# A change to a kernel

A Trainium2 kernel in raw Bass. Each change is traced through the code before it is run; then its result is given, and at the end why.

## The inputs

From the reference program:

~~~python
D_MODEL = 1024
BATCH = 1
SEQ = 256
DEPTH = 1
EPS = 1e-5
NEG_INF = -1e30
A_HEADS = 8
A_HEAD_DIM = 64
A_WIDTH = A_HEADS * A_HEAD_DIM
A_PATTERNS = ((128, 1), (512, 4), (2048, 16))
A_QBLOCK = 64
B_HEADS = 8
B_NOPE = 64
B_ROPE = 32
B_V = 64
B_WIDTH = B_HEADS * B_V
Q_LORA = 256
KV_LORA = 128
ROPE_THETA = 10000.0
B_QBLOCK = 128
OFF_QA = 0
OFF_KA = OFF_QA + A_WIDTH
OFF_VA = OFF_KA + A_WIDTH
OFF_CQ = OFF_VA + A_WIDTH
OFF_CKV = OFF_CQ + Q_LORA
OFF_KR = OFF_CKV + KV_LORA
OFF_GA = OFF_KR + B_ROPE
OFF_GB = OFF_GA + D_MODEL
IN_COLS = OFF_GB + D_MODEL
N_EXPERTS = 32
TOP_K = 4
D_EXPERT = D_MODEL
SWIGLU_LIMIT = 7.0
SWIGLU_ALPHA = 1.702
MOE_BLOCK = 256
kernel_name = "hybrid_dilated_mla_moe_encoder"
_drawn_inputs = setup_inputs
def setup_inputs(seed: int = 0) -> dict:
    key = jax.random.key(seed)
    ks = jax.random.split(key, 20)
    n = jax.random.normal
    f = jnp.float32
    return {
        "x": n(ks[0], (BATCH, SEQ, D_MODEL), f),
        "norm1_g": 1.0 + 0.02 * n(ks[1], (DEPTH, D_MODEL), f),
        "w_in": n(ks[2], (DEPTH, D_MODEL, IN_COLS), f) * D_MODEL ** -0.5,
        "q_a_norm_g": 1.0 + 0.02 * n(ks[3], (DEPTH, Q_LORA), f),
        "kv_a_norm_g": 1.0 + 0.02 * n(ks[4], (DEPTH, KV_LORA), f),
        "w_uq": n(ks[5], (DEPTH, Q_LORA, B_HEADS, B_NOPE + B_ROPE), f) * Q_LORA ** -0.5,
        "w_uk": n(ks[6], (DEPTH, KV_LORA, B_HEADS, B_NOPE), f) * KV_LORA ** -0.5,
        "w_uv": n(ks[7], (DEPTH, KV_LORA, B_HEADS, B_V), f) * KV_LORA ** -0.5,
        "w_a_out": n(ks[8], (DEPTH, A_WIDTH, D_MODEL), f) * A_WIDTH ** -0.5,
        "w_b_out": n(ks[9], (DEPTH, B_WIDTH, D_MODEL), f) * B_WIDTH ** -0.5,
        "w_o": n(ks[10], (DEPTH, D_MODEL, D_MODEL), f) * D_MODEL ** -0.5,
        "norm2_g": 1.0 + 0.02 * n(ks[11], (DEPTH, D_MODEL), f),
        "w_router": n(ks[12], (DEPTH, D_MODEL, N_EXPERTS), f) * D_MODEL ** -0.5,
        "b_router": 0.01 * n(ks[13], (DEPTH, N_EXPERTS), f),
        "w_gate_up": n(ks[14], (DEPTH, N_EXPERTS, D_MODEL, 2 * D_EXPERT), f) * D_MODEL ** -0.5,
        "b_gate_up": 0.02 * n(ks[15], (DEPTH, N_EXPERTS, 2 * D_EXPERT), f),
        "w_down": n(ks[16], (DEPTH, N_EXPERTS, D_EXPERT, D_MODEL), f) * D_EXPERT ** -0.5,
        "b_down": 0.02 * n(ks[17], (DEPTH, N_EXPERTS, D_MODEL), f),
        "final_g": 1.0 + 0.02 * n(ks[18], (D_MODEL,), f),
    }
def setup_inputs(seed=0):
    import zlib
    import numpy as np
    out = dict(_drawn_inputs(seed))
    spreads = {}
    factors = {'q_a_norm_g': 8.0,
     'kv_a_norm_g': 5.21,
     'b_gate_up': 5.153,
     'b_down': 24.136,
     'final_g': 24.584,
     'norm2_g': 3.252,
     'b_router': 4.075}
    for name, (base, spread) in spreads.items():
        noise = np.random.default_rng([zlib.crc32(name.encode()), seed]).standard_normal(out[name].shape)
        drawn = base * np.exp(spread * noise) if base else spread * noise
        out[name] = __import__('jax').numpy.asarray(drawn.astype(out[name].dtype))
    for name, factor in factors.items():
        out[name] = (out[name] * factor).astype(out[name].dtype)
    return out
~~~

## The kernel

This version passes the check below. Parts that the changes do not touch are left out, as marked.

~~~python
import math
from contextlib import ExitStack
import numpy as np
import concourse.bass as bass
from concourse import mybir
F32 = mybir.dt.float32
I32 = mybir.dt.int32
ALU = mybir.AluOpType
ACT = mybir.ActivationFunctionType
AX_X = mybir.AxisListType.X
P = 128
D = 1024
SEQ = 256
TT = SEQ // P
KT = D // P
EPS = 1e-5
HEADS = 8
HD = 64
AW = HEADS * HD
NOPE, ROPE = 64, 32
# ... lines 21 to 26 left out
SCALE_B = QK_B ** -0.5
# ... lines 28 to 30 left out
E = 32
# ... lines 32 to 34 left out
CAP = 64
ROUNDS = SEQ // CAP
BANK = 512
SLOT = 2048
RING = 24
LATE = 16
COLS = 20
FRONT = [("latent", 2), ("qk", 4), ("v", 2), ("uq", 1), ("uk", 1), ("uv", 1), ("gates", 8), ("out", 4), ("wo", 4)]
# ... lines 43 to 45 left out
N_FRONT = sum(n for _, n in FRONT)
UP_SLOTS = KT
DOWN_SLOTS = KT // 2
PER_EXPERT = UP_SLOTS + DOWN_SLOTS
PAIR = RING // PER_EXPERT
SPAN = 4
TURNS = E // PAIR
# ... lines 53 to 63 left out
    before = (p[:, None] < p[None, :]).astype(np.float32)
# ... lines 65 to 72 left out
    at, place = 0, {}
# ... lines 74 to 76 left out
    return np.concatenate([a.astype(np.float32) for a in parts.values()], 1), place
def rows_of(w, per):
    k, n = w.shape[0] // P, w.shape[1]
    return w.reshape(k // per, per, P, n).transpose(0, 2, 1, 3).reshape(k // per, P, per * n)
def pack_front(w_in, w_uq, w_uk, w_uv, w_a_out, w_b_out, w_o):
    slots = list(rows_of(w_in[:, OFF_LATENT:OFF_GATES], 4)) + list(rows_of(w_in[:, 0:2 * AW], 2))
    slots += list(rows_of(w_in[:, 2 * AW:3 * AW], 4))
    slots += list(rows_of(w_uq.reshape(Q_RANK, -1), 2)) + [w_uk.reshape(KV_RANK, -1), w_uv.reshape(KV_RANK, -1)]
    for g in range(8):
        slots += list(rows_of(w_in[:, OFF_GATES + g * 2 * P:OFF_GATES + (g + 1) * 2 * P], KT))
    for half in range(2):
        for w in (w_a_out, w_b_out):
            slots += list(rows_of(w[:, half * BANK:(half + 1) * BANK], 4))
    slots += list(rows_of(w_o, 2))
    packed = np.zeros((len(slots), P, SLOT), np.float32)
    for n, a in enumerate(slots):
        packed[n, :, :a.shape[1]] = a
    return packed
def pack_columns(x, *norms):
    packed = np.zeros((P, COLS + KT * SEQ), np.float32)
    at = 0
    for g in norms:
        packed[:, at:at + len(g) // P] = g.reshape(-1, P).T
        at += len(g) // P
    packed[:, COLS:] = x.T.reshape(KT, P, SEQ).transpose(1, 0, 2).reshape(P, -1)
    return packed
def pack_experts(w_gate_up, w_down):
# ... lines 104 to 111 stand in the diff
    with ExitStack() as ctx:
        def sb(name, shape, dt=F32):
            return ctx.enter_context(nc.sbuf_tensor(name, shape, dt))
        def sem(name):
            return ctx.enter_context(nc.semaphore(name))
        ring = sb("ring", [P, RING, SLOT])
# ... lines 118 to 120 left out
        sums = sb("sums", [P, 16])
# ... lines 122 to 133 left out
        flat = ring.rearrange("p s n -> p (s n)")
        def view(area, at, *shape):
            at += late[area][0] * SLOT
# ... lines 137 to 166 left out
        x2 = held(0, TT, D)
# ... lines 168 to 171 left out
        sig, y_e = (held(4096 + n * BANK, BANK) for n in range(2))
        actT, act_v = gate_c, up_c
# ... lines 174 to 176 left out
        gatedT = held(5888, 2, TT, P)
# ... lines 178 to 186 left out
        gf = flat[:, PER_EXPERT * SLOT:PER_EXPERT * SLOT + D]
        final = shaped(flat[:, (PER_EXPERT + 1) * SLOT:(PER_EXPERT + 2) * SLOT], TT, D)
# ... lines 189 to 194 left out
        slots, before, ones, fold = (cst(n) for n in ("slots", "before", "ones", "fold"))
        ps = ctx.enter_context(nc.psum_tensor("ps", [P, 8, BANK], F32))
        GATE, UP, Y, MIX, SUM = 0, 1, 2, 3, 4
# ... lines 198 to 201 left out
        s_bias, s_gf = sem("bias_loaded"), sem("final_g_loaded")
        opened = sem("sums_opened")
        loaded = [sem(f"slot_loaded{s}") for s in range(RING)]
        grouped = [sem(f"group_loaded{g}") for g in range(RING // SPAN)]
        freed = sem("ring_freed")
        squares, power, ms = sem("squares"), sem("power"), sem("mean_squares")
# ... lines 208 to 232 left out
        gT_done, gT_ready, up_done, clamped, sig_ready = (sem(n) for n in ("gatedT_done", "gatedT_ready", "up_done", "clamped", "sig_ready"))
        act_ready, actT_done, actT_ready, y_ready = (sem(n) for n in ("act_ready", "actT_done", "actT_ready", "y_ready"))
        first_banks = sem("first_banks_done")
        clamped2, raised, scattered = sem("clamped_up"), sem("raised"), sem("scattered")
        v_loaded, v_pick, v_gathered, v_xT, v_gTd, v_gT = (sem("over_" + n) for n in (
# ... lines 238 to 245 stand in the diff
        out_rows = out[0].rearrange("(t p) d -> p t d", p=P)
        up_rows = up_units.rearrange("s p n -> p s n")
        down_rows = down_units.rearrange("s p n -> p s n")
        front_rows = front_slots.rearrange("s p n -> p s n")
        def slot(n, *shape):
            return shaped(ring[:, n % LATE, 0:int(np.prod(shape))], *shape)
        def front_loads(at):
            return len(range(at, N_FRONT, LATE)) if at < LATE else 0
# ... lines 254 to 259 left out
        def fine(turn, at):
            return turn in (0, 1, TURNS - 1) or turn == TURNS - 2 and at % 2 == 0
        block = ctx.enter_context(nc.Block())
        @block.sync
        def _(sp):
            widths = {"latent": 4 * LATENT, "uq": 2 * HEADS * QK_B, "uk": HEADS * NOPE, "uv": HEADS * HD}
            front = []
            for name, count in FRONT:
                w = widths.get(name, SLOT)
                for n in range(FIRST[name], FIRST[name] + count):
                    front.append((ring[:, n % LATE, 0:w], front_rows[:, n, 0:w]))
# ... lines 271 to 273 left out
            def latent_half(n, half, signal):
                a, z = half * 2 * LATENT, (half + 1) * 2 * LATENT
                sp.dma_start(front[n][0][:, a:z], front[n][1][:, a:z]).then_inc(signal, 16)
# ... lines 277 to 285 left out
            sp.dma_start(const[:, :], table[:, 0:fixed_width]).then_inc(s_ident, 16)
            for n, (dst, src) in enumerate(front):
# ... lines 288 to 291 left out
                sp.dma_start(dst, src).then_inc(loaded[n % LATE], 16)
                if n == FIRST["qk"]:
                    sp.dma_start(tables, table[:, fixed_width:front_width]).then_inc(s_const, 16)
                if n == FIRST["qk"] + 3:
                    sp.dma_start(bias_tables, table[:, front_width:table_width]).then_inc(s_tab, 16)
# ... lines 297 to 299 left out
            def unit(i, g):
                u, j = divmod(g, PER_EXPERT // SPAN)
                if j < UP_SLOTS // SPAN:
                    return up_rows[:, bass.ds(i * (PAIR * UP_SLOTS // SPAN) + (u * UP_SLOTS // SPAN + j), 1), :]
                return down_rows[:, bass.ds(i * (PAIR * DOWN_SLOTS // SPAN) + (u * DOWN_SLOTS // SPAN + j - UP_SLOTS // SPAN), 1), :]
            def expert_load(i, at):
                g, part = divmod(at, SPAN)
                sp.dma_start(ring[:, at:at + 1, :], unit(i, g)[:, :, part * SLOT:(part + 1) * SLOT]).then_inc(loaded[at], 16)
            def after_front(ats):
                for at in ats:
                    sp.wait_ge(freed, max(range(at, N_FRONT, LATE)) + 1)
                    expert_load(0, at)
            def half_load(i, half, to, signal):
                sp.dma_start(to, unit(i, 0)[:, :, half * F:(half + 1) * F]).then_inc(signal, 16)
# ... lines 314 to 317 left out
            sp.wait_ge(freed, max(range(0, N_FRONT, LATE)) + 1)
# ... lines 319 to 335 left out
            def group_load(i, g):
                sp.wait_ge(freed, i * RING + (N_FRONT - RING + SPAN * (g + 1)))
                sp.dma_start(ring[:, SPAN * g:SPAN * (g + 1), :], unit(i, g)).then_inc(grouped[g], 16)
            def fine_load(i, at):
                sp.wait_ge(freed, i * RING + (N_FRONT - RING + at + 1))
                expert_load(i, at)
            sp.wait_ge(freed, N_FRONT + 1)
            half_load(1, 1, ring[:, 0:1, F:2 * F], loaded[0])
            order = (*range(UP_SLOTS), *range(PER_EXPERT, PER_EXPERT + UP_SLOTS), *range(UP_SLOTS, PER_EXPERT), *range(PER_EXPERT + UP_SLOTS, RING))
            for n in range(1, RING):
                sp.wait_ge(freed, N_FRONT + n + 1)
                expert_load(1, order[n])
            with sp.Fori(2, TURNS - 2) as i:
                for g in range(RING // SPAN):
                    group_load(i, g)
            for at in range(0, RING, 2):
# ... lines 352 to 363 stand in the diff
            sp.wait_ge(over_ready, 1)
            any_over = sp.value_load(over[0:1, ROUNDS * E:ROUNDS * E + 1])
            with sp.If(any_over > 0):
                done = sp.alloc_register("over_done_sp")
                sp.reg_mov(done, 0)
                with sp.Fori(1, ROUNDS) as r:
                    with sp.Fori(0, E) as e:
                        need = sp.value_load(over[0:1, bass.ds(r * E + e, 1)])
                        with sp.If(need > 0):
                            k = sp.snap(done)
                            row, low = sp.snap(e * (UP_SLOTS // SPAN)), sp.snap(e * (DOWN_SLOTS // SPAN))
                            sp.reg_add(done, done, 1)
                            sp.wait_ge(scattered, k + 1)
                            for j in range(UP_SLOTS // SPAN):
                                sp.dma_start(ring[:, SPAN * j:SPAN * (j + 1), :], up_rows[:, bass.ds(row + j, 1), :]).then_inc(v_loaded, 16)
                            for j in range(DOWN_SLOTS // SPAN):
                                at = UP_SLOTS + SPAN * j
# ... lines 381 to 390 stand in the diff
            pool.memset(eps[:, :], -0.5).then_inc(zeroed, 1)
            pool.memset(all_ones, 1.0).then_inc(ones_set, 1)
            pool.wait_ge(zeroed, 1)
            for t in range(TT):
                pool.wait_ge(ms, t + 1)
                pool.tensor_tensor(sums[:, 2 + t:3 + t], sums[:, 2 + t:3 + t], eps[:, 0:1], ALU.pow).then_inc(power, 1)
            pool.wait_ge(ms, 3)
            pool.tensor_tensor(sums[:, 8:12], sums[:, 8:12], eps[:, 0:4], ALU.pow).then_inc(power, 1)
            steps = 0
            def turn(rows, a, b, heads):
                nonlocal steps
                half = ROPE // 2
# ... lines 403 to 406 left out
                pool.tensor_tensor(a, rows, c, ALU.mult).then_inc(pool_step, 1)
                pool.tensor_tensor(b, rows, s, ALU.mult).then_inc(pool_step, 1)
                steps += 2
                pool.wait_ge(pool_step, steps)
                if heads:
                    pool.tensor_tensor(rows[:, :, :, 0:half], a[:, :, :, 0:half], b[:, :, :, half:ROPE], ALU.add)
                    return pool.tensor_tensor(rows[:, :, :, half:ROPE], a[:, :, :, half:ROPE], b[:, :, :, 0:half], ALU.add)
                pool.tensor_tensor(rows[:, :, 0:half], a[:, :, 0:half], b[:, :, half:ROPE], ALU.add)
                return pool.tensor_tensor(rows[:, :, half:ROPE], a[:, :, half:ROPE], b[:, :, 0:half], ALU.add)
# ... lines 416 to 422 left out
            for k in range(HEADS):
                if k >= 2:
                    pool.wait_ge(max_ready, k - 1)
                pool.tensor_scalar(bias_a[:, k % 2, :], dist, -2.0 ** (-8.0 * (k + 1) / HEADS), None, ALU.mult).then_inc(pool_step, 1)
# ... lines 427 to 432 left out
            pool.memset(y_e, 0.0).then_inc(cleared, 1)
# ... lines 434 to 436 left out
            for n in range(2 * TT):
                t = n % TT
                pool.wait_ge(ms, 4 + n)
                pool.tensor_tensor(sums[:, 2 + t:3 + t], sums[:, 2 + t:3 + t], eps[:, 0:1], ALU.pow).then_inc(power, 1)
# ... lines 441 to 444 left out
        def _(act):
            act.wait_ge(zeroed, 1)
            act.activation(warm[:, 0:1], eps[:, 0:1], ACT.Square)
            for t in range(TT):
                act.wait_ge(s_x[t], 16)
                act.activation(squared[:, t, 0:BANK], xrow[:, t, 0:BANK], ACT.Square, scale=D ** -0.5,
                               accum_out=sums[:, 12 + 2 * t:13 + 2 * t]).then_inc(squares, 1)
            for t in range(TT):
                act.wait_ge(freed, through("latent"))
                act.activation(cn[:, t, 0:Q_RANK], ps[:, 4 + t, 0:Q_RANK], ACT.Square, accum_out=sums[:, 4 + t:5 + t])
                act.activation(cn[:, t, Q_RANK:], ps[:, 4 + t, Q_RANK:Q_RANK + KV_RANK], ACT.Square,
                               accum_out=sums[:, 6 + t:7 + t]).then_inc(lat_sq, 1)
# ... lines 457 to 460 left out
            def exps(k):
                act.wait_ge(max_ready, k + 1)
                for t in range(TT):
                    src, scale = (probs[:, k % 2, t, :], 1.0) if k < HEADS else (ps[:, k % 2, t * SEQ:(t + 1) * SEQ], SCALE_B)
                    last = act.activation(probs[:, k % 2, t, :], src, ACT.Exp, bias=soft[:, k % 2, t:t + 1], scale=scale,
                                          accum_out=soft[:, k % 2, 2 + t:3 + t])
                last.then_inc(exp_done, 1)
            def take_probsT(k):
                act.wait_ge(pT_ps, k + 1)
                act.activation(probsT[:, k % 2], ps[:, 2 + k % 2, :].rearrange("p (a b) -> p a b", a=TT), ACT.Copy).then_inc(pT_ready, 1)
# ... lines 471 to 476 left out
            for p in range(HEADS // 2):
# ... lines 478 to 482 left out
                if p < 2:
                    act.wait_ge(*((uq_half, 1), (freed, through("uq")))[p])
                    act.activation(qb[:, p, 0:5 * QK_B], ps[:, 6, 0:5 * QK_B], ACT.Copy)
                    act.activation(qb[:, p, 5 * QK_B:], ps[:, 7, 0:3 * QK_B], ACT.Copy).then_inc(qb_ready, 1)
# ... lines 487 to 494 left out
            for p in range(HEADS // 2):
                act.wait_ge(bT_ps, 2 * p + 1)
                act.activation(qTb[0:QK_B, 2 * p:2 * p + 2, :], ps[0:QK_B, 4 + (2 * p + 2) % 4, :].rearrange("p (a b) -> p a b", a=2),
                               ACT.Copy).then_inc(bq_ready, 1)
# ... lines 499 to 504 left out
            for q in range(4):
                act.dma_start(up_bias[q * E:(q + 1) * E, :], b_gate_up[0][:, q * BANK:(q + 1) * BANK]).then_inc(s_bias, 16)
            act.wait_ge(freed, through("gates"))
            act.dma_start(x2, x_rows).then_inc(s_xagain, 16)
            act.wait_ge(cleared, 1)
            for n in range(2):
                act.dma_start(y_e[n * CAP:n * CAP + E, :], b_down[0][:, n * BANK:(n + 1) * BANK]).then_inc(down_bias_in, 16)
# ... lines 512 to 514 left out
            def x2_square(t, n):
                act.wait_ge(x2_ready, (1, 2, 3, 5)[2 * t + n])
                act.activation(ps[:, SUM + 2 * t + n, :], x2[:, t, n * BANK:(n + 1) * BANK], ACT.Square, scale=D ** -0.5,
                               accum_out=sums[:, 4 + 2 * t + n:5 + 2 * t + n]).then_inc(x2_sq, 1)
# ... lines 519 to 524 left out
            act.activation(x2T[:, 4:8, :], ps[:, 1, :].rearrange("p (a b) -> p a b", a=4), ACT.Copy).then_inc(x2T_a, 1)
# ... lines 526 to 533 left out
            for t in range(TT):
                act.wait_ge(top_ready, t + 1)
                last = act.activation(expo[:, t, :], logits[:, t, 0:E], ACT.Exp, bias=sums[:, 12 + t:13 + t])
            last.then_inc(expo_ready, 1)
            act.activation(warm[:, 1:2], eps[:, 0:1], ACT.Sigmoid)
            def take_gatedT(b, bank=MIX):
                return act.activation(gatedT[:, b].rearrange("p a b -> p (a b)"), ps[:, bank, 0:TT * P], ACT.Copy)
            act.wait_ge(first_ps, 1)
            take_gatedT(1, Y).then_inc(y_ready, 1)
            def first_pair():
                for u in range(PAIR):
                    act.wait_ge(gT_done, u + 1)
                    take_gatedT(u).then_inc(gT_ready, 1)
                    act.wait_ge(clamped, u + 1)
                    act.activation(sig, gate_c, ACT.Sigmoid, scale=ALPHA).then_inc(sig_ready, 1)
                act.wait_ge(freed, N_FRONT + PAIR * UP_SLOTS + DOWN_SLOTS)
# ... lines 550 to 555 stand in the diff
                    take_gatedT(u).then_inc(gT_ready, 1)
                    act.wait_ge(clamped, E - PAIR + u + 1)
# ... lines 558 to 565 stand in the diff
                    if isinstance(i, int) and (e < PAIR or e >= E - PAIR):
                        continue
                    act.wait_ge(gT_done, e + 1)
                    take_gatedT(u % 2).then_inc(gT_ready, 1)
                    act.wait_ge(clamped, e + 1)
                    act.activation(sig, gate_c, ACT.Sigmoid, scale=ALPHA).then_inc(sig_ready, 1)
                    act.wait_ge(freed, i * (UNROLL * PER_EXPERT) + (N_FRONT + (u + 1) * PER_EXPERT))
                    act.activation(y_e, ps[:, Y, :], ACT.Copy).then_inc(y_ready, 1)
# ... lines 574 to 581 left out
            with act.If(any_over > 0):
                done = act.alloc_register("over_done_act")
                act.reg_mov(done, 0)
                with act.Fori(1, ROUNDS) as r:
                    with act.Fori(0, E) as e:
                        need = act.value_load(over[0:1, bass.ds(r * E + e, 1)])
                        with act.If(need > 0):
                            k = act.snap(done)
                            act.wait_ge(v_gTd, k + 1)
                            take_gatedT(0).then_inc(v_gT, 1)
                            act.wait_ge(v_cl, k + 1)
                            act.activation(sig, gate_c, ACT.Sigmoid, scale=ALPHA).then_inc(v_sig, 1)
                            act.wait_ge(v_yd, k + 1)
                            act.activation(y_e, ps[:, Y, :], ACT.Copy).then_inc(v_y, 1)
# ... lines 596 to 616 stand in the diff
            step = [0]
            def step_wait():
                dve.wait_ge(dve_step, step[0])
            def stepped(ins):
                ins.then_inc(dve_step, 1)
                step[0] += 1
            for k in range(KT):
                if k in (0, 2, 4):
                    dve.wait_ge(s_xT[k // 2], 16)
                dve.tensor_scalar(hT[:, k, :], hT[:, k, :], g1[:, k:k + 1], None, ALU.mult).then_inc(hT_ready, 1)
            dve.wait_ge(s_ident, 16)
            for t in range(TT):
                dve.wait_ge(s_x[t], 16)
                stepped(dve.tensor_tensor_reduce(squared[:, t, BANK:D], xrow[:, t, BANK:D], xrow[:, t, BANK:D], 1.0 / D, 0.0,
                                                 ALU.mult, ALU.add, sums[:, 13 + 2 * t:14 + 2 * t]))
                step_wait()
                dve.wait_ge(squares, t + 1)
                dve.scalar_tensor_tensor(out=sums[:, 2 + t:3 + t], in0=sums[:, 12 + 2 * t:13 + 2 * t], scalar=EPS,
                                         in1=sums[:, 13 + 2 * t:14 + 2 * t], op0=ALU.add, op1=ALU.add).then_inc(ms, 1)
            for t in range(TT):
                dve.wait_ge(power, t + 1)
                dve.tensor_scalar(diag[:, t, :], ident, sums[:, 2 + t:3 + t], None, ALU.mult).then_inc(diag_ready, 1)
            dve.wait_ge(row_ready, 1)
            for j in range(4):
                dve.wait_ge(*((hT_read, 1), (freed, 1), (hT_read, 2), (freed, 2))[j])
                dve.tensor_tensor(hT[:, 2 * j:2 * j + 2, :], hT[:, 2 * j:2 * j + 2, :], ps[:, 6, 0:SEQ].unsqueeze(1).to_broadcast([P, 2, SEQ]),
                                  ALU.mult).then_inc(hT_normed, 1)
# ... lines 644 to 649 left out
            dve.tensor_scalar(sums[:, 8:12], sums[:, 8:12], EPS, None, ALU.add).then_inc(ms, 1)
# ... lines 651 to 653 left out
            dve.wait_ge(power, 3)
# ... lines 655 to 668 left out
            dve.tensor_scalar(cT[:, 2, :], ps[:, 5, 0:SEQ], gkv, None, ALU.mult).then_inc(cT_ready, 1)
            def maxes(k):
# ... lines 671 to 683 left out
                dve.tensor_scalar(soft[:, b, 0:2], soft[:, b, 6:8], -1.0 if k < HEADS else -SCALE_B, None, ALU.mult).then_inc(max_ready, 1)
# ... lines 685 to 715 left out
            dve.tensor_tensor(router_w, router_w, g2_col.unsqueeze(2).to_broadcast([P, KT, E]), ALU.mult).then_inc(router_ready, 1)
# ... lines 717 to 736 left out
            def residual(t, n, part=slice(0, BANK)):
                dve.wait_ge(*((wo_done, 1), (wo_done, 1), (wo_done, 2), (freed, through("wo")))[2 * t + n])
                a, z = n * BANK + part.start, n * BANK + part.stop
                dve.tensor_tensor(x2[:, t, a:z], x2[:, t, a:z], ps[:, SUM + 2 * t + n, part], ALU.add).then_inc(x2_ready, 1)
# ... lines 741 to 743 left out
            def take_last_x2T(part):
                dve.wait_ge(x2T_ps, 4 + part)
                dve.tensor_copy(x2T[:, 4 + 2 * part:6 + 2 * part, :],
                                ps[:, (MIX, UP)[part], 0:2 * P].rearrange("p (a b) -> p a b", a=2)).then_inc(x2T_v, 1)
            def mean_square(t):
                return dve.scalar_tensor_tensor(out=sums[:, 2 + t:3 + t], in0=sums[:, 4 + 2 * t:5 + 2 * t], scalar=EPS,
                                                in1=sums[:, 5 + 2 * t:6 + 2 * t], op0=ALU.add, op1=ALU.add)
            def choose(t):
                dve.wait_ge(power, 4 + t)
# ... lines 753 to 763 left out
                dve.tensor_scalar(sums[:, 12 + t:13 + t], best[:, t, 0:1], -1.0, None, ALU.mult).then_inc(top_ready, 1)
# ... lines 765 to 776 left out
            def take_xT(to, rows, k):
                n = to.shape[2]
                scale = g2_col[:, k:k + n].unsqueeze(2).unsqueeze(3).to_broadcast([P, n, PAIR, CAP])
# ... lines 780 to 784 left out
            mean_square(0).then_inc(ms, 1)
# ... lines 786 to 794 left out
            mean_square(1).then_inc(ms, 1)
# ... lines 796 to 798 left out
            take_xT(homes(0, 0)[:, :, 0:2], ps[:, GATE, 0:SEQ], 0).then_inc(xT_low, 1)
            dve.wait_ge(gathered_mid, 1)
            take_xT(homes(0, 0)[:, :, 2:4], ps[:, MIX, 0:SEQ], 2).then_inc(xT_mid, 1)
# ... lines 802 to 825 left out
            dve.tensor_scalar(over[0:1, ROUNDS * E:ROUNDS * E + 1], sums[0:1, 14:15], float(CAP), None, ALU.is_gt).then_inc(over_ready, 1)
# ... lines 827 to 845 left out
            def raise_and_activate(e):
                dve.wait_ge(clamped, e + 1)
                dve.wait_ge(clamped2, e + 1)
                dve.scalar_tensor_tensor(out=up_c, in0=up_c, scalar=1.0, in1=gate_c, op0=ALU.add, op1=ALU.mult).then_inc(raised, 1)
                dve.wait_ge(raised, e + 1)
                dve.wait_ge(sig_ready, e + 1)
                dve.tensor_tensor(act_v, up_c, sig, ALU.mult).then_inc(act_ready, 1)
            def pair_chain(e, base):
                dve.wait_ge(up_done, e + 1)
                clamp_up().then_inc(clamped2, 1)
                dve.wait_ge(freed, base + UP_SLOTS)
# ... lines 857 to 859 left out
            def spare_actT(pair):
                dve.tensor_copy(spare[pair % 2], ps[:, MIX, :].rearrange("p (a n) -> p a n", a=2)).then_inc(actT_ready, 1)
            def first_pair():
# ... lines 863 to 869 left out
                dve.tensor_copy(actT, ps[:, MIX, :]).then_inc(actT_ready, 1)
# ... lines 871 to 873 left out
                take_xT(homes(1, 1), ps[:, MIX, :], 4).then_inc(xT_ready, 1)
                build_gated(1, PAIR + 1, PAIR + 1).then_inc(gated_ready, 1)
            def last_pair():
# ... lines 877 to 879 left out
                pair_chain(E - 1, base + UP_SLOTS)
                dve.tensor_copy(actT, ps[:, MIX, :]).then_inc(actT_ready, 1)
            def experts(i):
                for u in range(UNROLL):
# ... lines 884 to 892 left out
                    dve.wait_ge(freed, i * (UNROLL * PER_EXPERT) + (N_FRONT + u * PER_EXPERT + UP_SLOTS))
# ... lines 894 to 896 left out
                    dve.tensor_copy(actT, ps[:, MIX, :]).then_inc(actT_ready, 1)
                    dve.wait_ge(gathered, e + 2)
                    take_xT(homes(u // PAIR + 1, u % PAIR), ps[:, UP, :], 4 * (u % PAIR)).then_inc(xT_ready, 1)
                    build_gated(u % 2, e + 2, e + 2).then_inc(gated_ready, 1)
            first_pair()
            experts(0)
            with dve.Fori(1, E // UNROLL - 1) as i:
# ... lines 904 to 909 stand in the diff
                dve.wait_ge(scattered, 1)
                done = dve.alloc_register("over_done_dve")
                dve.reg_mov(done, 0)
                with dve.Fori(1, ROUNDS) as r:
                    with dve.Fori(0, E) as e:
                        need = dve.value_load(over[0:1, bass.ds(r * E + e, 1)])
                        with dve.If(need > 0):
                            k = dve.snap(done)
# ... lines 918 to 920 left out
                            dve.tensor_tensor(xT_over, ps[:, MIX, :].rearrange("p (k s) -> p k s", k=KT),
                                              g2_col.unsqueeze(2).to_broadcast([P, KT, CAP]), ALU.mult).then_inc(v_xT, 1)
                            dve.wait_ge(v_up, k + 1)
                            clamp_up().then_inc(v_cl2, 1)
                            dve.wait_ge(v_gate, k + 1)
                            clamp_gate().then_inc(v_cl, 1)
                            dve.wait_ge(v_cl, k + 1)
                            dve.wait_ge(v_cl2, k + 1)
                            dve.scalar_tensor_tensor(out=up_c, in0=up_c, scalar=1.0, in1=gate_c, op0=ALU.add, op1=ALU.mult).then_inc(v_raised, 1)
                            dve.wait_ge(v_raised, k + 1)
                            dve.wait_ge(v_sig, k + 1)
                            dve.tensor_tensor(act_v, up_c, sig, ALU.mult).then_inc(v_act, 1)
                            dve.wait_ge(v_aTd, k + 1)
                            dve.tensor_copy(actT, ps[:, MIX, :]).then_inc(v_aT, 1)
# ... lines 935 to 958 stand in the diff
                pe.wait_ge(loaded[n % LATE], 16 * (n // LATE + 1))
            pe.wait_ge(ones_set, 1)
            for n in range(9):
                pe.matmul(ps[:, 7, 0:P], all_ones, all_ones, start=True, stop=True)
            for k in range(KT):
# ... lines 964 to 999 left out
            def scores_a(p):
                for t in range(TT):
                    for o in range(2):
                        rows = slice(o * HD, (o + 1) * HD)
# ... lines 1004 to 1134 left out
            def turn_last_rows(part):
                pe.wait_ge(x2_ready, 4 + part)
# ... lines 1137 to 1158 left out
            def picked(bank, q, k, t, first, last):
                return pe.matmul(ps[:, bank, q * 2 * CAP:(q + 1) * 2 * CAP], x2[:, t, k * P:(k + 1) * P], pick[:, t, :], start=first, stop=last,
                                 skip_group_check=True)
            def gather_first(t, ks):
                for k in ks:
                    bank, q = ((GATE, k), (MIX, k - 2), (Y, k - 4))[min(k // 2, 2)]
# ... lines 1165 to 1227 left out
            def lhs(rows, k):
                a = k % 4 * P + k // 4 * CAP
                return rows[:, a:a + CAP]
            def halves(at):
                return ring[:, at, 0:F], ring[:, at, F:2 * F]
# ... lines 1233 to 1240 left out
            def up_biases(b):
                for bank, n in ((GATE, 0), (UP, 1), (GATE, 1), (UP, 0)):
                    rows = slice(E * (2 * (bank - GATE) + n), E * (2 * (bank - GATE) + n + 1))
                    pe.matmul(ps[n * CAP:(n + 1) * CAP, bank, :], expert_row[rows, b, :], up_bias[rows, :], start=False, stop=False,
                              skip_group_check=True)
            def spare_lhs(pair):
                return lambda k: spare[pair % 2][:, k % 4 // 2, k % 2 * P + k // 4 * CAP:k % 2 * P + (k // 4 + 1) * CAP]
            def down_tile(k, w, first, last, act_of=lambda k: lhs(actT, k), bank=Y):
                for n in range(2):
                    done = pe.matmul(ps[n * CAP:(n + 1) * CAP, bank, :], act_of(k), w[:, n * BANK:(n + 1) * BANK],
                                     start=first, stop=last, skip_group_check=True)
                return done
            def scatter(b, n):
                t, half = divmod(n, 2)
                rows = slice(half * CAP, (half + 1) * CAP)
                return pe.matmul(ps[:, SUM + n, :], gatedT[rows, b, t, :], y_e[rows, :], start=False, stop=False, skip_group_check=True)
            pe.wait_ge(down_bias_in, 32)
            pe.wait_ge(xT_low, 1)
            def fine_count(turn, at):
                return 16 * (front_loads(at) + sum(fine(n, at) for n in range(turn + 1)))
            def first_pair():
                def first_weights(at):
                    pe.wait_ge(loaded[at], fine_count(0, at))
# ... lines 1264 to 1267 left out
                def first_down(u, act_of):
                    for j in range(DOWN_SLOTS):
                        w = first_weights(u * PER_EXPERT + UP_SLOTS + j)
                        down_tile(2 * j, w[0], j == 0, False, act_of)
                        down_tile(2 * j + 1, w[1], False, j == DOWN_SLOTS - 1, act_of).then_inc(freed, 1)
# ... lines 1273 to 1288 left out
                pe.wait_ge(y_ready, 1)
# ... lines 1290 to 1293 left out
                for k in range(KT):
# ... lines 1295 to 1298 left out
                    up_tile(homes(0, k // 4)[:, 1, k % 4, :], k, first_weights(PER_EXPERT + k), up_done).then_inc(freed, 1)
# ... lines 1300 to 1309 left out
                pe.wait_ge(y_ready, 2)
# ... lines 1311 to 1323 left out
            def last_pair():
                def last_weights(at):
                    pe.wait_ge(loaded[at], fine_count(TURNS - 1, at))
                    return halves(at)
                pair = E // PAIR - 1
                for u in range(PAIR):
                    e = E - PAIR + u
                    for k in range(KT):
# ... lines 1332 to 1335 left out
                        up_tile(homes(pair, k // 4)[:, u, k % 4, :], k, last_weights(u * PER_EXPERT + k), up_done).then_inc(freed, 1)
# ... lines 1337 to 1343 left out
                    if u == 0:
                        pe.wait_ge(y_ready, e + 1)
                        for n in range(2 * TT):
                            scatter(1, n)
                        pe.wait_ge(clamped2, e + 1)
                        pe.wait_ge(clamped, e + 1)
                for j in range(DOWN_SLOTS):
                    w = last_weights(UP_SLOTS + j)
                    down_tile(2 * j, w[0], j == 0, False, spare_lhs(1))
                    down_tile(2 * j + 1, w[1], False, j == DOWN_SLOTS - 1, spare_lhs(1)).then_inc(freed, 1)
                pe.wait_ge(gT_ready, E)
# ... lines 1355 to 1375 stand in the diff
                    e = i * UNROLL + u
                    if static and (e < PAIR or e >= E - PAIR):
                        continue
                    b = u % 2
                    pair = u // PAIR
                    def use(j):
                        at = u % PAIR * PER_EXPERT + j
                        turn = i * (UNROLL // PAIR) + pair
                        if static and fine(turn, at):
                            pe.wait_ge(loaded[at], fine_count(turn, at))
                        elif at % SPAN == 0 and not (static and turn == TURNS - 2):
                            pe.wait_ge(grouped[at // SPAN], i * (16 * UNROLL // PAIR) + 16 * (pair - 1))
                        return halves(at)
# ... lines 1389 to 1395 left out
                    pe.wait_ge(y_ready, e + 1)
                    for n in range(2 * TT):
                        scatter(1 - b, n)
# ... lines 1399 to 1409 left out
                    for j in range(DOWN_SLOTS):
                        w = use(UP_SLOTS + j)
                        down_tile(2 * j, w[0], j == 0, False)
                        down_tile(2 * j + 1, w[1], False, j == DOWN_SLOTS - 1).then_inc(freed, 1)
                    pe.wait_ge(xT_ready, e + 2)
            first_pair()
            experts(0)
            with pe.Fori(1, E // UNROLL - 1) as i:
# ... lines 1418 to 1426 stand in the diff
                done = pe.alloc_register("over_done_pe")
                pe.reg_mov(done, 0)
                with pe.Fori(1, ROUNDS) as r:
                    with pe.Fori(0, E) as e:
                        need = pe.value_load(over[0:1, bass.ds(r * E + e, 1)])
                        with pe.If(need > 0):
                            k = pe.snap(done)
# ... lines 1434 to 1437 left out
                            pe.wait_ge(v_loaded, k * (16 * PER_EXPERT // SPAN) + 16 * PER_EXPERT // SPAN)
                            for j in range(KT):
                                last = up_tile(xT_over[:, j, :], j, halves(j), v_up)
                                if j == 0:
                                    up_biases(0)
                            last.then_inc(v_gate, 1)
# ... lines 1444 to 1447 left out
                            for j in range(KT):
                                last = down_tile(j, slot(UP_SLOTS + j // 2, 2, D)[:, j % 2, :], j == 0, j == KT - 1)
                            last.then_inc(v_yd, 1)
                            pe.wait_ge(v_y, k + 1)
                            for n in range(2 * TT):
                                last = scatter(0, n)
                            last.then_inc(scattered, 1)
                            pe.reg_add(done, done, 1)
# ... lines 1456 to 1460 left out
def kernel(**inputs):
    import concourse.bacc as bacc
    from concourse.bass_utils import run_bass_kernel_spmd
    nc = bacc.Bacc("TRN2", target_bir_lowering=False, num_devices=1, dynamic_dma_scratch_size=1024)
    given = {"x": np.ascontiguousarray(inputs["x"])}
    given["x_cols"] = pack_columns(*(np.asarray(inputs[name])[0] for name in ("x", "norm1_g", "q_a_norm_g", "kv_a_norm_g", "norm2_g")))
# ... lines 1467 to 1472 stand in the diff
        arrays[f"in_{name}"] = a
        args.append(nc.dram_tensor(f"in_{name}", a.shape, mybir.dt.from_np(a.dtype), kind="ExternalInput").ap())
    out = nc.dram_tensor("out", (1, SEQ, D), F32, kind="ExternalOutput").ap()
    build(nc, *args, out)
    return run_bass_kernel_spmd(nc, [arrays], core_ids=[0]).results[0]["out"]
~~~

## The check

Each version is built for the chip and then run in the instruction-level simulator with its race detector on. The run must end, and the outputs must be finite and agree with the reference within bounds. A version can fail by a data race, a semaphore race, a deadlock, NaN or inf, wrong values, a read of memory that it has not written, or a refusal by the build. The simulator fills memory that was never written with NaN and refuses most reads of bytes that still belong to an earlier tile. The race detector takes semaphore waits and drains, with what follows from them, as order. Queue order serves between TensorE's matmuls and transposes, except in the row-tile case below; on another engine it does not order a compute instruction's write after an earlier compute instruction's read, whatever the distance. It also counts as data races, when nothing orders them, two engines on one PSUM bank and 32-partition quadrant, reads included; two matmuls from different row tiles of one tiling mode into one bank and quadrant; and two Pool instructions in which different Q7 cores both read or both write the same 16 partitions, the cores being counted from each operand's start partition. A wait on an engine's compute instruction covers its earlier compute instructions. Most reads of SBUF or PSUM bytes last written under another tensor's name are refused, padding included.

## Change 1, to the kernel above

~~~diff
--- before.py
+++ after.py
@@ -104,8 +104,10 @@
     ups = w_gate_up.reshape(E, KT // SPAN, SPAN, P, 2 * F).transpose(0, 1, 3, 2, 4).reshape(-1, P, SPAN * SLOT)
     downs = w_down.reshape(E, KT, P, D).transpose(0, 2, 1, 3).reshape(-1, P, SPAN * SLOT)
     return np.ascontiguousarray(ups), np.ascontiguousarray(downs)
+def pack_last_down(w):
+    return np.ascontiguousarray(w.reshape(KT, P, 2, BANK).transpose(1, 2, 0, 3).reshape(P, -1))
 def build(nc, x, x_cols, w_router, b_router, b_gate_up, b_down, final_g,
-          front_slots, up_units, down_units, table, out):
+          front_slots, up_units, down_units, last_down, table, out):
     place = constants()[1]
     table_width = sum(n for _, n in place.values())
     fixed_width, front_width = place["cos"][0], place["dist"][0]
@@ -238,8 +240,8 @@
             "loaded", "pick", "gathered", "xT", "gatedT_done", "gatedT"))
         v_up, v_cl, v_sig, v_act, v_aTd, v_aT, v_yd, v_y = (sem("over_" + n) for n in (
             "up_done", "clamped", "sig", "act", "actT_done", "actT", "y_done", "y"))
-        v_gate, v_cl2, v_raised = sem("over_gate_done"), sem("over_clamped_up"), sem("over_raised")
-        last_half = sem("last_half_loaded")
+        v_gate, v_cl2, v_raised, v_again = sem("over_gate_done"), sem("over_clamped_up"), sem("over_raised"), sem("over_squares")
+        last_half, last_quarter = sem("last_half_loaded"), sem("last_quarter_loaded")
         weighed = sem("weighed")
         fin_sq, fin_ready, fin_odd, s_out = sem("fin_squares"), sem("fin_ready"), sem("fin_odd_ready"), sem("stored")
         x_rows = x[0].rearrange("(t p) d -> p t d", p=P)
@@ -352,12 +354,20 @@
                 g, part = divmod(at, SPAN)
                 sp.wait_ge(freed, (TURNS - 2) * RING + (N_FRONT - RING + at + 2))
                 sp.dma_start(ring[:, at:at + 2, :], unit(TURNS - 2, g)[:, :, part * SLOT:(part + 2) * SLOT]).then_inc(loaded[at], 16)
-            for at in order[:RING - 1]:
+            for at in order[:RING - DOWN_SLOTS]:
                 fine_load(TURNS - 1, at)
-            sp.wait_ge(freed, N_FRONT + (TURNS - 1) * RING)
-            for half, signal in enumerate((last_half, loaded[RING - 1])):
-                part = slice(half * D, (half + 1) * D)
-                sp.dma_start(ring[:, RING - 1:RING, part], unit(TURNS - 1, RING // SPAN - 1)[:, :, (SPAN - 1) * SLOT + half * D:(SPAN - 1) * SLOT + (half + 1) * D]).then_inc(signal, 16)
+            def last_down_load(a, z, signal):
+                at, rows = RING - DOWN_SLOTS + a // SLOT, last_down.rearrange("p (a n) -> p a n", a=1)
+                sp.dma_start(ring[:, at:at + 1, a % SLOT:a % SLOT + z - a], rows[:, :, a:z]).then_inc(signal, 16)
+            for j in range(DOWN_SLOTS):
+                at = RING - DOWN_SLOTS + j
+                sp.wait_ge(freed, (TURNS - 1) * RING + (N_FRONT - RING + at + 1))
+                if j < DOWN_SLOTS - 1:
+                    last_down_load(j * SLOT, (j + 1) * SLOT, loaded[at])
+            a, z = (DOWN_SLOTS - 1) * SLOT, DOWN_SLOTS * SLOT
+            last_down_load(a, a + SLOT // 2, last_half)
+            last_down_load(a + SLOT // 2, z - SLOT // 4, last_quarter)
+            last_down_load(z - SLOT // 4, z, loaded[RING - 1])
             sp.wait_ge(freed, N_FRONT + (TURNS - 1) * RING + PER_EXPERT + 1)
             sp.dma_start(gf, final_g.rearrange("(a d) -> a d", a=1).to_broadcast([P, D])).then_inc(s_gf, 16)
             sp.wait_ge(freed, N_FRONT + E * PER_EXPERT)
@@ -381,10 +391,9 @@
                                 sp.dma_start(ring[:, at:at + SPAN, :], down_rows[:, bass.ds(low + j, 1), :]).then_inc(v_loaded, 16)
                         sp.nop()
                 sp.nop()
-            for n, m in enumerate((0, 3)):
-                t, cols = m // 2, slice(m % 2 * BANK, (m % 2 + 1) * BANK)
-                sp.wait_ge(fin_ready, n + 1)
-                sp.dma_start(out_rows[:, t:t + 1, cols], final[:, t:t + 1, cols]).then_inc(s_out, 16)
+            for t in range(TT):
+                sp.wait_ge(fin_ready, t + 1)
+                sp.dma_start(out_rows[:, t:t + 1, BANK:D], final[:, t:t + 1, BANK:D]).then_inc(s_out, 16)
             sp.wait_ge(s_out, 16 * 2 * TT)
         @block.gpsimd
         def _(pool):
@@ -550,6 +559,10 @@
                 act.activation(y_e, ps[:, Y, :], ACT.Copy).then_inc(y_ready, 1)
                 act.wait_ge(freed, N_FRONT + PAIR * PER_EXPERT)
                 act.activation(y_e, ps[:, Y, :], ACT.Copy).then_inc(y_ready, 1)
+            def final_square(t, n):
+                act.wait_ge(*((first_banks, 2 * n + t + 1) if n + t < 2 else (scattered, 1)))
+                return act.activation(x2[:, t, n * BANK:(n + 1) * BANK], ps[:, SUM + 2 * t + n, :], ACT.Square, scale=D ** -0.5,
+                                      accum_out=sums[:, 4 + 2 * t + n:5 + 2 * t + n]).then_inc(fin_sq, 1)
             def last_pair():
                 for u in range(PAIR):
                     act.wait_ge(gT_done, E - PAIR + u + 1)
@@ -558,8 +571,13 @@
                     act.activation(sig, gate_c, ACT.Sigmoid, scale=ALPHA).then_inc(sig_ready, 1)
                 act.wait_ge(freed, N_FRONT + E * PER_EXPERT - DOWN_SLOTS)
                 act.activation(y_e, ps[:, Y, :], ACT.Copy).then_inc(y_ready, 1)
+                act.wait_ge(freed, N_FRONT + E * PER_EXPERT - DOWN_SLOTS // 2)
+                act.activation(y_e[:, 0:SEQ], ps[:, MIX, 0:SEQ], ACT.Copy).then_inc(y_ready, 1)
+                final_square(0, 0)
+                act.wait_ge(weighed, 1)
+                final_square(1, 0)
                 act.wait_ge(freed, N_FRONT + E * PER_EXPERT)
-                act.activation(y_e, ps[:, MIX, :], ACT.Copy).then_inc(y_ready, 1)
+                act.activation(y_e[:, SEQ:BANK], ps[:, GATE, 0:SEQ], ACT.Copy).then_inc(y_ready, 1)
             def experts(i):
                 for u in range(UNROLL):
                     e = i * UNROLL + u
@@ -596,21 +614,20 @@
                             act.wait_ge(scattered, k + 2)
                             act.reg_add(done, done, 1)
                         act.nop()
+                for t in range(TT):
+                    act.activation(x2[:, t, 0:BANK], ps[:, SUM + 2 * t, :], ACT.Square, scale=D ** -0.5,
+                                   accum_out=sums[:, 4 + 2 * t:5 + 2 * t]).then_inc(v_again, 1)
                 act.nop()
             for t in range(TT):
-                for n in range(2):
-                    act.wait_ge(*((first_banks, 1), (first_banks, 2), (weighed, 1), (scattered, 1))[2 * t + n])
-                    act.activation(x2[:, t, n * BANK:(n + 1) * BANK], ps[:, SUM + 2 * t + n, :], ACT.Square, scale=D ** -0.5,
-                                   accum_out=sums[:, 4 + 2 * t + n:5 + 2 * t + n]).then_inc(fin_sq, 1)
-            def last_scale(m, ready):
-                t, cols = m // 2, slice(m % 2 * BANK, (m % 2 + 1) * BANK)
+                final_square(t, 1)
+            def last_scale(t):
                 act.wait_ge(power, 6 + t)
-                act.wait_ge(weighed, ready)
-                act.activation(final[:, t, cols], final[:, t, cols], ACT.Copy, scale=sums[:, 2 + t:3 + t]).then_inc(fin_odd, 1)
-                act.wait_ge(fin_odd, m)
-                act.dma_start(out_rows[:, t:t + 1, cols], final[:, t:t + 1, cols]).then_inc(s_out, 16)
-            last_scale(1, 3)
-            last_scale(2, 1)
+                act.activation(final[:, t, 0:BANK], final[:, t, 0:BANK], ACT.Copy, scale=sums[:, 2 + t:3 + t]).then_inc(fin_odd, 1)
+                act.wait_ge(fin_odd, t + 1)
+                act.dma_start(out_rows[:, t:t + 1, 0:BANK], final[:, t:t + 1, 0:BANK]).then_inc(s_out, 16)
+            act.wait_ge(weighed, 2)
+            for t in range(TT):
+                last_scale(t)
             act.wait_ge(s_out, 16 * 2 * TT)
         @block.vector
         def _(dve):
@@ -904,6 +921,13 @@
                 experts(i)
             experts(E // UNROLL - 1)
             last_pair()
+            def weigh(t):
+                return dve.tensor_tensor(final[:, t, 0:BANK], ps[:, SUM + 2 * t, :], gf[:, 0:BANK], ALU.mult)
+            dve.wait_ge(s_gf, 16)
+            dve.wait_ge(first_banks, 2)
+            weigh(1).then_inc(weighed, 1)
+            dve.wait_ge(fin_sq, 1)
+            weigh(0).then_inc(weighed, 1)
             dve.wait_ge(over_ready, 1)
             any_over = dve.value_load(over[0:1, ROUNDS * E:ROUNDS * E + 1])
             with dve.If(any_over > 0):
@@ -935,24 +959,17 @@
                             dve.wait_ge(scattered, k + 2)
                             dve.reg_add(done, done, 1)
                         dve.nop()
+                dve.wait_ge(v_again, TT)
+                for t in range(TT):
+                    weigh(t)
                 dve.nop()
-            def weigh(t, n):
-                dve.wait_ge(*((fin_sq, 1), (fin_sq, 2), (first_banks, 3))[2 * t + n])
-                dve.tensor_tensor(final[:, t, n * BANK:(n + 1) * BANK], ps[:, SUM + 2 * t + n, :], gf[:, n * BANK:(n + 1) * BANK], ALU.mult).then_inc(weighed, 1)
-            dve.wait_ge(s_gf, 16)
-            weigh(1, 0)
-            weigh(0, 0)
-            dve.wait_ge(fin_sq, 2)
-            mean_square(0).then_inc(ms, 1)
-            weigh(0, 1)
-            dve.wait_ge(fin_sq, 4)
-            mean_square(1).then_inc(ms, 1)
-            dve.wait_ge(weighed, 2)
-            dve.wait_ge(power, 6)
-            dve.tensor_scalar(final[:, 0, 0:BANK], final[:, 0, 0:BANK], sums[:, 2:3], None, ALU.mult).then_inc(fin_ready, 1)
-            dve.wait_ge(power, 7)
-            dve.scalar_tensor_tensor(out=final[:, 1, BANK:D], in0=ps[:, SUM + 3, :], scalar=sums[:, 3:4], in1=gf[:, BANK:D],
-                                     op0=ALU.mult, op1=ALU.mult).then_inc(fin_ready, 1)
+            for t in range(TT):
+                dve.wait_ge(fin_sq, 3 + t)
+                mean_square(t).then_inc(ms, 1)
+            for t in range(TT):
+                dve.wait_ge(power, 6 + t)
+                dve.scalar_tensor_tensor(out=final[:, t, BANK:D], in0=ps[:, SUM + 2 * t + 1, :], scalar=sums[:, 2 + t:3 + t], in1=gf[:, BANK:D],
+                                         op0=ALU.mult, op1=ALU.mult).then_inc(fin_ready, 1)
         @block.tensor
         def _(pe):
             def arrived(n):
@@ -1355,21 +1372,40 @@
                 pe.wait_ge(act_ready, E)
                 turn(act_v).then_inc(actT_done, 1)
                 pe.wait_ge(actT_ready, E)
-                for j in range(DOWN_SLOTS):
-                    at = PER_EXPERT + UP_SLOTS + j
-                    if j == DOWN_SLOTS - 1:
-                        pe.wait_ge(last_half, 16)
-                        w = halves(at)
-                    else:
-                        w = last_weights(at)
-                    down_tile(2 * j, w[0], j == 0, False, bank=MIX)
-                    if j == DOWN_SLOTS - 1:
-                        w = last_weights(at)
-                    down_tile(2 * j + 1, w[1], False, j == DOWN_SLOTS - 1, bank=MIX).then_inc(freed, 1)
-                    if j == 1:
-                        pe.wait_ge(y_ready, E)
-                        for n in range(2 * TT):
-                            scatter(0, n)
+                def part_of_down(half, k, w):
+                    for n in range(2):
+                        done = pe.matmul(ps[n * CAP:(n + 1) * CAP, (MIX, GATE)[half], 0:SEQ], lhs(actT, k), w[:, n * SEQ:(n + 1) * SEQ],
+                                         start=k == 0, stop=k == KT - 1, skip_group_check=True)
+                    return done
+                def scatter_half(half):
+                    for m, (t, n) in enumerate(((0, 0), (1, 1), (0, 1), (1, 0))):
+                        rows = slice(n * CAP, (n + 1) * CAP)
+                        done = pe.matmul(ps[:, SUM + 2 * t + half, n * SEQ:(n + 1) * SEQ], gatedT[rows, 1, t, :], y_e[rows, half * SEQ:(half + 1) * SEQ],
+                                         start=False, stop=False, skip_group_check=True)
+                        if m >= 2:
+                            done.then_inc(scattered if half and m == 3 else first_banks, 1)
+                for half in range(2):
+                    for k in range(KT):
+                        at = PER_EXPERT + UP_SLOTS + 2 * half + k // 4
+                        if at == RING - 1:
+                            if k in (4, 6):
+                                pe.wait_ge((last_half, last_quarter)[k // 2 - 2], 16)
+                            if k == 7:
+                                pe.wait_ge(loaded[at], fine_count(TURNS - 1, at))
+                        elif k % 4 == 0:
+                            last_weights(at)
+                        last = part_of_down(half, k, ring[:, at, k % 4 * BANK:(k % 4 + 1) * BANK])
+                        if k % 4 == 3:
+                            last.then_inc(freed, 1)
+                            if half == 0 and k == 3:
+                                pe.wait_ge(y_ready, E)
+                                for n in range(2 * TT):
+                                    scatter(0, n)
+                            if half == 1 and k == 3:
+                                pe.wait_ge(y_ready, E + 1)
+                                scatter_half(0)
+                pe.wait_ge(y_ready, E + 2)
+                scatter_half(1)
             def experts(i):
                 static = isinstance(i, int)
                 for u in range(UNROLL):
@@ -1418,9 +1454,6 @@
                 experts(i)
             experts(E // UNROLL - 1)
             last_pair()
-            pe.wait_ge(y_ready, E + 1)
-            for n in range(2 * TT):
-                scatter((E - 1) % 2, n).then_inc(first_banks if n < 3 else scattered, 1)
             pe.wait_ge(over_ready, 1)
             any_over = pe.value_load(over[0:1, ROUNDS * E:ROUNDS * E + 1])
             with pe.If(any_over > 0):
@@ -1467,6 +1500,7 @@
     given.update({name: np.ascontiguousarray(inputs[name]) for name in INPUTS[1:]})
     given["front"] = pack_front(*(np.asarray(inputs[name])[0] for name in FRONT_WEIGHTS))
     given["up"], given["down"] = pack_experts(np.asarray(inputs["w_gate_up"])[0], np.asarray(inputs["w_down"])[0])
+    given["last_down"] = pack_last_down(np.asarray(inputs["w_down"])[0, E - 1])
     given["table"] = constants()[0]
     arrays, args = {}, []
     for name, a in given.items():
~~~

### Trace

1. The hunks in order.
- Host: `pack_last_down` and the new input `last_down`.
- New semaphores `v_again` and `last_quarter`.
- sp: ring slots 20 to 23 of the last turn are loaded from `last_down`; stores of `final[:, t, BANK:D]` follow `fin_ready`.
- act: `final_square` is new; `last_pair` copies `y_e` in two halves from MIX and GATE; the overflow branch squares again; `last_scale` is rewritten.
- dve: `weigh(t)` moves before the branch and repeats inside it; the final scaling covers banks 5 and 7.
- pe: `part_of_down` and `scatter_half`; the closing scatter is removed.
- Constants: PER_EXPERT 12, PAIR 2, TURNS 16, N_FRONT 27; GATE 0, Y 2, MIX 3, SUM 4 to 7.

2. Layout. `last_down[p, half*4096 + k*512 + c]` holds `w[k*128+p, half*512+c]`. pe reads slot `20 + 2*half + k//4` at column `k%4*512`, flat offset `half*4096 + k*512`, which agrees. Rows `n*64` of the bank receive output columns `half*512 + n*256` onward. `scatter_half` writes bank `SUM+2t+half` at columns `n*256` from `y_e[rows n, half*256:]`, the same output columns.

3. Loads. `order[:20]` leaves out 20 to 23. The waits are `freed >= 363+at+1`: 384, 385, 386, 387; the last equals the old `N_FRONT + 15*24 = 387`. Slot 23 is cut into 0:1024 (`last_half`, k=4,5), 1024:1536 (`last_quarter`, k=6) and 1536:2048 (`loaded[23]`, k=7). pe waits on index `k//2-2` = 0 at k=4 and 1 at k=6. Each `loaded[at]` still gets one increment in the last turn, so `fine_count` holds.

4. `freed` in the last pair. Start 387, sixteen up tiles give 403, the first down 407, and the new loop adds 408, 409 (half 0 complete), 410, 411. act waits 407, 409 and 411, each at the end of a group. Nothing is miscounted.

5. PSUM banks on pe and act.
- MIX is written after `actT_ready >= E`, the dve read of MIX; act reads it at 409 and pe then writes GATE and SUM only.
- GATE is written after `act_ready >= E`, which follows `clamped` and `clamped2` waits on dve.
- `y_ready` reaches E after the Y copy, E+1 after the MIX copy, E+2 after the GATE copy; pe waits on those values.
- act overwrites `y_e[:, 0:SEQ]` at 409, after `scatter(0, n)` issued at k=3; a wait on a later pe instruction covers those reads.
- The copy to `y_e[:, 256:512]` is disjoint from what `scatter_half(0)` reads.

6. Row tiles in `scatter_half`. Are two row tiles writing one bank unordered? The order for half 0 is bank 4 rows 0:64, bank 6 rows 64:128, bank 4 rows 64:128, bank 6 rows 0:64. Bank 4 is written at m=0 from row tile 0 and at m=2 from row tile 64; bank 6 at m=1 from tile 64 and m=3 from tile 0. Every output spans `ps[:, ...]`, all 128 partitions, so all four quadrants are shared. Both have K=64 and 128 output partitions, one tiling mode. No `wait_ge` stands inside the loop; `then_inc` on m=2 and m=3 orders only the readers.

The old `scatter` sent rows 0:64 to banks 4 and 6 only and rows 64:128 to banks 5 and 7 only, so this pairing is new. The Trainium skill, page "PSUM — Partial Sum Buffer", states that different row tiles cannot access one bank at the same time, that software has to synchronise them, and that disjoint columns of a bank still collide.

Does the interleave give order? m=0 to m=3 share a row tile, as do m=1 and m=2. That yields no chain from m=0 to m=2: m=0 and m=1 are themselves across row tiles. The check says queue order does not serve across row tiles of one tiling mode in one bank and quadrant. The wait `y_ready >= E+1` comes before m=0 and orders only earlier work: it follows `freed >= 409`, which covers `scatter(0, n)`. So m=0 against m=2 in bank 4 is an unordered pair on every schedule.

7. End semaphores. `first_banks` gets 1 (bank 4 complete), 2 (bank 6), 3 (bank 5); `scattered` gets 1 (bank 7). `final_square` waits: (0,0) on 1, (1,0) on 2, (0,1) on 3, (1,1) on `scattered` 1. These match the banks read.

8. act against dve on PSUM. dve `weigh(1)` reads bank 6 at `first_banks >= 2`; act reads bank 6 only after `weighed >= 1`. `weigh(0)` reads bank 4 after `fin_sq >= 1`. At the end dve reads bank 5 after `fin_sq >= 3` and bank 7 after `fin_sq >= 4`. These pairs are closed. Act reading bank 4 at `first_banks >= 1` while m=3 writes bank 6 is a different bank.

9. `final` and `gf` alias the ring: slots 13 and 12. `weigh(1)` now writes slot 13 earlier. Its last pe read is the up tile of expert 31, before `first_banks`, so it is covered. `gf` loads at `freed >= 400`, and dve waits on `s_gf`. Both are views of `flat`, one tensor name. The squares write `x2`, whose gathers precede the pe increments waited on.

10. Deadlock? act waits `first_banks >= 1`, which needs `y_ready` E+1, issued by act just before. `weighed >= 1` needs dve past `last_pair`, `s_gf` and `first_banks >= 2`; none needs later act work. pe's `y_ready >= E+2` needs act past `weighed >= 1` and 411. No cycle forms.

11. Final scaling. act writes `final[:, t, 0:BANK]` after `weighed >= 2` and `power >= 6+t`; dve writes the other columns. `s_out` receives four stores, 64, as awaited. `mean_square(0)` reads `sums` 4 and 5, covered by `fin_sq >= 3`.

12. Overflow branch. The repeated `weigh(t)` carries no increment; act's `last_scale` follows `power`, which follows dve's later `ms` increments and so covers it. The repeated act squares rewrite `x2` and `sums` on one engine after waits inside the loop only. The overflow scatter against `weigh(0)` depends on lines 1418 to 1437, partly left out. Whether any expert exceeds 64 tokens depends on data, with a mean of 32.

13. Weighing. Layout, counts and reader waits close; no hang or wrong value was found. The overflow items are conditional and come later. The pair in step 6 is met on every run at the first `scatter_half(0)`: two row tiles writing bank 4 with no wait between them. The forecast is a data race on PSUM; the remaining doubt is whether the detector treats the interleaved order as sufficient.

Verdict before the run: it fails with a data race (chance of passing: 30 in 100).

### Result

The version failed with a data race.

~~~text
PsumBankConflict: PSUM bank conflict (core 0): PE WRITE(ps) and the earlier PE WRITE(ps) both use PSUM bank 4, partitions 0-31, and nothing orders them: the earlier instruction is PE instruction #2797 and engine PE is only synchronized with PE instructions through #2788. PSUM collision: two Tensor Engine matmuls from different row tiles (stationary operands at SBUF partitions 0 and 64, tiling mode 64x128) write the same PSUM bank quadrant (partitions 0-127 and 0-127) without ordering. The PE array runs different row tiles of one tiling mode concurrently; on trn2 this is NRT error 1004 (PSUM_COLLISION) at 4 or more fp32 columns per matmul and silently wrong sums at 1-2 columns.
Prior Instruction I-3440 :  PE Matmult wait:S[y_ready]>=33 out=[dt.float32@ps_set+2048:[[4096, 128], [1, 256]]] in=[dt.float32@work_set+4628:[[7060, 64], [1, 256]], dt.float32@work_set+6164:[[7060, 64], [1, 128]]] start_tensor_calc=False stop_tensor_calc=False tile_size=(64, 128) tile_position=(0, 0) 
Current Instruction I-3442 :  PE Matmult out=[dt.float32@ps_set+2304:[[4096, 128], [1, 256]]] in=[dt.float32@work_set+456468:[[7060, 64], [1, 256]], dt.float32@work_set+458004:[[7060, 64], [1, 128]]] start_tensor_calc=False stop_tensor_calc=False tile_size=(64, 128) tile_position=(64, 0)  update:S[first_banks_done]++1
~~~

## Trying a fix

Step 6 found this pair: I-3440 and I-3442 are `m` = 0 and `m` = 2 of `scatter_half(0)`, positions (0, 0) and (64, 0), both in bank 4. The repair needs a completion wait before `m` = 2, which also closes bank 6 and half 1.

~~~diff
--- before.py
+++ after.py
@@ -243,4 +243,5 @@
         v_gate, v_cl2, v_raised, v_again = sem("over_gate_done"), sem("over_clamped_up"), sem("over_raised"), sem("over_squares")
         last_half, last_quarter = sem("last_half_loaded"), sem("last_quarter_loaded")
+        crossed = sem("row_tiles_crossed")
         weighed = sem("weighed")
         fin_sq, fin_ready, fin_odd, s_out = sem("fin_squares"), sem("fin_ready"), sem("fin_odd_ready"), sem("stored")
@@ -1381,6 +1382,10 @@
                     for m, (t, n) in enumerate(((0, 0), (1, 1), (0, 1), (1, 0))):
                         rows = slice(n * CAP, (n + 1) * CAP)
+                        if m == 2:
+                            pe.wait_ge(crossed, half + 1)
                         done = pe.matmul(ps[:, SUM + 2 * t + half, n * SEQ:(n + 1) * SEQ], gatedT[rows, 1, t, :], y_e[rows, half * SEQ:(half + 1) * SEQ],
                                          start=False, stop=False, skip_group_check=True)
+                        if m == 1:
+                            done.then_inc(crossed, 1)
                         if m >= 2:
                             done.then_inc(scattered if half and m == 3 else first_banks, 1)
~~~

The increment on `m` = 1 covers `m` = 0, so the wait orders both banks' pairs; the counts are 1 and 2, and no deadlock arises. One semaphore is added. A remaining risk is the overflow branch, which likely gathers from `x2` after `final_square` has overwritten its first halves; that matters only if an expert exceeds 64 tokens. Another hidden race is possible, but the other waits traced close. Chance of passing: 80 in 100.

The patched version passed the check.

The run confirms that one completion wait per half orders the cross-tile pairs; the patched version was not run on a chip. The patch cures the fault and gives up only the overlap of `m` = 0 and 1 with `m` = 2 and 3. The overflow branch is untested by any message: its gather is left out, so the forecast's remark on `x2` is a guess. If it reads `x2`, the destination in `final_square` needs mending.

## Why change 1 failed

The check's text decides it: queue order serves between TensorE's matmuls and transposes except across row tiles of one tiling mode in one bank and quadrant. The Trainium skill, page "PSUM — Partial Sum Buffer", agrees and leaves the synchronising to software. Before the change, `scatter` kept each bank to one row tile: rows 0:64 to 4 and 6, rows 64:128 to 5 and 7. A chip would be harmed: that page reports error 1004 at 4 or more fp32 columns per matmul, and these write 256.

The trace in hindsight. Step 6 decided it. No printed line contradicts the other deciding steps, 3, 4, 7 and 8, but step 9 is incomplete. It says that the gathers from `x2` precede the squares, yet change 1 moved the n=0 squares ahead of the overflow branch. If the gather there (left out) reads `x2`, as `picked` does, those squares overwrite columns 0:512 before it whenever the branch runs. The patched version still does this, and no message shows whether the branch ran, so the pass does not clear it. The result settles the doubt in step 13: interleaving the banks is not accepted as order. Step 5 (the `actT_ready` and `clamped` waits), step 9 (the pe reads of `x2`) and step 12 rested partly on left-out lines. The overflow doubts of step 12 stay open.

To carry over. When a change reorders or splits matmuls that occupy only some rows of the array, as the K=64 ones here do from SBUF partitions 0 and 64, list bank, quadrants and row tile for each matmul. Two matmuls of one tiling mode from different row tiles into one bank and quadrant need order from a semaphore wait or a drain that covers the earlier one, even at disjoint columns or with another matmul between.
